# A change to a kernel

A Trainium2 kernel in Tile. Each change is traced through the code before it is run; then its result is given, and at the end why.

## The inputs

From the reference program:

~~~python
D_MODEL = 1024
BATCH = 1
SEQ = 1024
DEPTH = 1
DEC_BATCH = 1
DEC_SEQ = 32
PAST_LEN = 512
CHUNK = 64
N_PREV_CHUNKS = 8
BAND_PAST = N_PREV_CHUNKS * CHUNK
BAND = BAND_PAST + CHUNK
HEAD_DIM = 64
D_MIX = D_MODEL
D_A = D_MIX // 2
D_B = D_MIX - D_A
N_HEADS_A = D_A // HEAD_DIM
N_HEADS_B = D_B // HEAD_DIM
REL_CLIP = 128
SB_BLOCK = 128
D_PLE = 256
RMS_EPS = 1e-6
D_IN = 4 * D_A + 4 * D_B
ATTN_SCALE = HEAD_DIM ** -0.5
NEG_INF = -1e30
SPLIT_IDX = [int(v) for v in np.cumsum([D_A] * 4 + [D_B] * 4)[:-1]]
kernel_name = "hybrid_band_stickbreaking_stream_step"
_drawn_inputs = setup_inputs
def setup_inputs(seed: int = 0) -> dict:
    key = jax.random.key(seed)
    ks = jax.random.split(key, 16)
    f32 = jnp.float32
    la = min(BAND_PAST, PAST_LEN)
    nrm = lambda k, shape: jax.random.normal(k, shape, f32)
    return {
        "x_prompt": nrm(ks[0], (BATCH, SEQ, D_MODEL)),
        "x_sample": nrm(ks[1], (DEC_BATCH, DEC_SEQ, D_MODEL)),
        "p_prompt": nrm(ks[2], (DEPTH, BATCH, SEQ, D_PLE)),
        "p_sample": nrm(ks[3], (DEPTH, DEC_BATCH, DEC_SEQ, D_PLE)),
        "cache_a_k": nrm(ks[4], (DEPTH, DEC_BATCH, la, N_HEADS_A, HEAD_DIM)),
        "cache_a_v": nrm(ks[5], (DEPTH, DEC_BATCH, la, N_HEADS_A, HEAD_DIM)),
        "cache_b_k": nrm(ks[6], (DEPTH, DEC_BATCH, PAST_LEN, N_HEADS_B, HEAD_DIM)),
        "cache_b_v": nrm(ks[7], (DEPTH, DEC_BATCH, PAST_LEN, N_HEADS_B, HEAD_DIM)),
        "g_pre": 1.0 + 0.05 * nrm(ks[8], (DEPTH, D_MODEL)),
        "w_in": nrm(ks[9], (DEPTH, D_MODEL, D_IN)) * D_MODEL ** -0.5,
        "rel_bias": 0.1 * nrm(ks[10], (DEPTH, N_HEADS_A, 2 * REL_CLIP + 1)),
        "w_out": nrm(ks[11], (DEPTH, D_MIX, D_MODEL)) * D_MIX ** -0.5,
        "g_post": 1.0 + 0.05 * nrm(ks[12], (DEPTH, D_MODEL)),
        "w_ple": nrm(ks[13], (DEPTH, D_PLE, D_MODEL)) * D_PLE ** -0.5,
        "w_ple_gate": nrm(ks[14], (DEPTH, D_MODEL, D_MODEL)) * D_MODEL ** -0.5,
    }
def setup_inputs(seed=0):
    import zlib
    import numpy as np
    out = dict(_drawn_inputs(seed))
    spreads = {}
    factors = {'rel_bias': 6.319}
    for name, (base, spread) in spreads.items():
        noise = np.random.default_rng([zlib.crc32(name.encode()), seed]).standard_normal(out[name].shape)
        drawn = base * np.exp(spread * noise) if base else spread * noise
        out[name] = __import__('jax').numpy.asarray(drawn.astype(out[name].dtype))
    for name, factor in factors.items():
        out[name] = (out[name] * factor).astype(out[name].dtype)
    return out
~~~

## The kernel

This version passes the check below. Parts that the changes do not touch are left out, as marked.

~~~python
from contextlib import ExitStack
import concourse.bass as bass
import concourse.tile as tile
from concourse import mybir
from concourse.masks import make_identity
from concourse._compat import with_exitstack
F32 = mybir.dt.float32
F32R = mybir.dt.float32r
AF = mybir.ActivationFunctionType
ALU = mybir.AluOpType
P = 128
D = 1024
SEQ = 1024
NS = 32
T = SEQ + NS
CH = 352
NCH = 3
KD = 8
PAST = 512
HD = 64
NEG = -1e30
EPS = 1e-6
SCALE = HD ** -0.5
NT = 9
def f(ap):
    return ap.bitcast(F32)
# ... lines 27 to 33 left out
):
    nc = tc.nc
    dma = nc.sync.dma_start
    const = ctx.enter_context(tc.tile_pool(name="const", bufs=1))
    dram = ctx.enter_context(tc.tile_pool(name="scratch", bufs=1, space=bass.MemoryType.DRAM))
    ps = ctx.enter_context(tc.tile_pool(name="ps", bufs=1, space=bass.MemoryType.PSUM))
    PS_BUFS = {"mm": 2, "S": 3, "T": 2, "PV": 1}
    def psum(tag, name):
        return ps.tile([P, 512], F32, tag=tag, name=name, bufs=PS_BUFS[tag])
    o_dr = [dram.tile([8, P, 2 * P], F32, tag=f"o_dr{g}", name=f"o_dr{g}") for g in range(4)]
    os_dr = dram.tile([8, P, NS], F32, tag="os_dr", name="os_dr")
    g_dr = dram.tile([8, P, T], F32, tag="g_dr", name="g_dr")
    r_dr = dram.tile([8, 768], F32, tag="r_dr", name="r_dr")
    ple_dr = dram.tile([T, D], F32, tag="ple_dr", name="ple_dr")
    small = ctx.enter_context(tc.tile_pool(name="small", bufs=1))
    wpool = ctx.enter_context(tc.tile_pool(name="wpool", bufs=1, side="right"))
    top = ExitStack()
    hnp = top.enter_context(tc.tile_pool(name="hnp", bufs=1, side="right"))
    hnh = [hnp.tile([P, KD, CH], F32R, tag=f"hnh{c}", name=f"hnh{c}") for c in range(NCH)]
    hnl = [hnp.tile([P, KD, CH], F32R, tag=f"hnl{c}", name=f"hnl{c}") for c in range(NCH)]
    at2 = top.enter_context(tc.tile_pool(name="at2", bufs=1, side="right"))
    at_stack = ExitStack()
    ident = const.tile([P, P], F32, tag="ident", name="ident")
    make_identity(nc, ident)
    halfp = const.tile([P, 1], F32, tag="halfp", name="halfp")
    nc.gpsimd.memset(halfp, -0.5)
    maskb = const.tile([P, P], F32, tag="maskb", name="maskb")
    nc.gpsimd.memset(maskb, 0.0)
    nc.gpsimd.affine_select(
        out=maskb, in_=maskb, pattern=[[-1, P]], base=0, channel_multiplier=1,
        compare_op=ALU.is_gt, fill=NEG,
    )
    masks = const.tile([P, NS], F32, tag="masks", name="masks")
    for h in range(4):
        dma(masks[h * NS:(h + 1) * NS, :], maskb[0:NS, 0:NS])
    qsS = const.tile([P, 4, NS], F32, tag="qsS", name="qsS")
    ksS = const.tile([P, 4, NS], F32, tag="ksS", name="ksS")
    vsT = const.tile([NS, 4, P], F32, tag="vsT", name="vsT")
    at = at_stack.enter_context(tc.tile_pool(name="at", bufs=1))
    def rstd_of(ms, name, n):
        r = small.tile([P, 1], F32, tag="rstd", name=name, bufs=4)
        nc.gpsimd.tensor_scalar(r[0:n], ms[0:n], EPS, None, ALU.add)
        nc.gpsimd.tensor_tensor(r[0:n], r[0:n], halfp[0:n], ALU.pow)
        return r
    NAMES = ["qA", "kA", "vA", "gA", "qB", "kB", "vB", "gB"]
    def load_w(kind, p):
        c0 = NAMES.index(kind) * 512 + p * P
        out = []
        for kh in range(2):
            n = f"{kind}{p}_{kh}"
            raw = wpool.tile([P, 4, P], F32, tag="wr", name="wr_" + n, bufs=4)
            dma(raw, w_in[0, kh * 512:(kh + 1) * 512, c0:c0 + P].rearrange("(k p) c -> p k c", p=P))
            hi = wpool.tile([P, 4, P], F32R, tag="wh", name="wh_" + n, bufs=4)
            lo = wpool.tile([P, 4, P], F32R, tag="wl", name="wl_" + n, bufs=4)
            nc.vector.tensor_copy(hi, raw)
            nc.gpsimd.tensor_tensor(lo, raw, f(hi), ALU.subtract)
            out.append((hi, lo))
        return out
    def load_x(t):
        n = min(P, T - t * P)
        xt = at.tile([P, D], F32, tag="om", name=f"x{t}", bufs=3)
        dma(xt[0:n], x_prompt[0, t * P:t * P + n, :] if t < 8 else x_sample[0])
        return xt, n
    def norm_tile(t, xt, n, gp):
        sq = at.tile([P, D], F32, tag="be", name=f"sq{t}", bufs=3)
        ms = small.tile([P, 1], F32, tag="ms", name=f"ms{t}", bufs=4)
        nc.scalar.activation(sq[0:n], xt[0:n], AF.Square, scale=1.0 / 32.0, accum_out=ms[0:n])
        r = rstd_of(ms, f"rs{t}", n)
        nc.vector.scalar_tensor_tensor(sq[0:n], xt[0:n], r[0:n], gp[0:n], ALU.mult, ALU.mult)
        for kh in range(2):
            pt = psum("T", f"ptx{t}_{kh}")
            for k in range(4):
                nc.tensor.transpose(pt[:, k * P:k * P + n], sq[0:n, (kh * 4 + k) * P:(kh * 4 + k + 1) * P], ident[0:n, 0:n])
            src = pt.rearrange("p (k t) -> p k t", k=4)
            lo_t, end = t * P, t * P + n
            a = lo_t
            while a < end:
                c = a // CH
                b = min(end, (c + 1) * CH)
                dst = (slice(None), slice(kh * 4, kh * 4 + 4), slice(a - c * CH, b - c * CH))
                sv = src[:, :, a - lo_t:b - lo_t]
                nc.scalar.copy(hnh[c][dst], sv)
                nc.vector.tensor_tensor(hnl[c][dst], sv, f(hnh[c][dst]), ALU.subtract)
                a = b
    def bias_rows():
        rb = at.tile([8, 257], F32, tag="om", name="rb", bufs=3)
        dma(rb, rel_bias[0])
        R = at.tile([8, 768], F32, tag="be", name="R", bufs=3)
        nc.gpsimd.memset(R, 0.0)
        nc.vector.tensor_scalar(R[:, 256:768], R[:, 256:768], rb[:, 0:1], None, ALU.add)
        nc.vector.tensor_copy(R[:, 0:256], rb[:, 0:256][:, ::-1])
        dma(r_dr, R)
    def bias_src(h, rows, first, cols):
        base = r_dr[h:h + 1, 640 - first - cols:641 - first]
        return bass.AP(tensor=base.tensor, offset=base.offset, ap=[[1, rows], [1, cols]])
    KDh, KLD, Lq, V2 = {}, {}, {}, {}
    def halves(h):
        return slice(h * HD, (h + 1) * HD), slice((1 - h) * HD, (2 - h) * HD)
    def prep_k(nm, h, st):
        r, o = halves(h)
        kd = at.tile([P, SEQ], F32R, tag=f"kd{h}", name=f"kd{nm}{h}")
        kl = at.tile([P, SEQ], F32R, tag=f"kl{h}", name=f"kl{nm}{h}")
        nc.vector.tensor_copy(kd[r], st[r, 0:SEQ])
        nc.vector.tensor_tensor(kl[r], st[r, 0:SEQ], f(kd[r]), ALU.subtract)
        dma(f(kd[o]), f(kd[r]))
        dma(f(kl[o]), f(kl[r]))
        KDh[h], KLD[h] = kd, kl
    def prep_q(nm, h, st):
        r, o = halves(h)
        L = at.tile([P, SEQ], F32R, tag=f"L{h}", name=f"L{nm}{h}")
        nc.vector.tensor_copy(L[r], st[r, 0:SEQ])
        nc.vector.tensor_tensor(L[o], st[r, 0:SEQ], f(L[r]), ALU.subtract)
        Lq[h] = L
    def prep_v(nm, h, tok):
        r, o = halves(h)
        v2 = at.tile([P, 8, P], F32R, tag=f"v2{h}", name=f"v2{nm}{h}")
        nc.vector.tensor_copy(v2[:, :, r], tok[:, 0:8, r])
        nc.vector.tensor_tensor(v2[:, :, o], tok[:, 0:8, r], f(v2[:, :, r]), ALU.subtract)
        V2[h] = v2
    def sidx(ab, p):
        return (0 if ab == "A" else 4) + p
    def token_major(ab, p, src, nm, b0):
        out = at2.tile([P, NT, P], F32, tag="tok", name=f"{nm}t{ab}{p}", bufs=2)
        for g0 in range(b0, 8, 4):
            pt = psum("T", f"pt{nm}{ab}{p}_{g0}")
            for b in range(4):
                nc.tensor.transpose(pt[:, b * P:(b + 1) * P], src[:, (g0 + b) * P:(g0 + b + 1) * P], ident)
            nc.scalar.copy(out[:, g0:g0 + 4, :], pt.rearrange("p (b c) -> p b c", b=4))
        pt = psum("T", f"pt{nm}{ab}{p}_s")
        nc.tensor.transpose(pt[0:NS, 0:P], src[:, SEQ:T], ident)
        nc.scalar.copy(out[0:NS, 8, :], pt[0:NS, 0:P])
        return out
    def cache_out(ab, p, tok, o_p, o_s):
        b0 = 4 if ab == "A" else 0
        h2 = slice(2 * p, 2 * p + 2)
        dma(o_p[0, 0, :, h2, :].rearrange("(b p) h d -> p b (h d)", p=P), tok[:, b0:8, :])
        dma(o_s[0, 0, :, h2, :].rearrange("p h d -> p (h d)"), tok[0:NS, 8, :])
    src_of = {}
    def col_steps(j):
# ... lines 173 to 175 left out
        box = {}
        steps = []
        def mms(c, part):
            if part == 0:
                if c == 0:
                    ensure(j)
                    ensure(j + 1)
                    if k != "g":
                        box["st"] = at2.tile([P, T], F32, tag="stg", name=f"st{kind}{p}", bufs=3)
# ... lines 185 to 194 left out
            if k == "g":
                sg = at2.tile([P, CH], F32, tag="sg", name=f"sg{kind}{p}_{c}", bufs=2)
# ... lines 197 to 206 left out
        def after_q():
            src_of["q", ab, p] = box["st"]
            nc.gpsimd.tensor_scalar(qsS[:, n % 4, :], box["st"][:, SEQ:T], 1.0, 1.0, ALU.mult, ALU.mult)
        def after_k():
            src_of["k", ab, p] = box["st"]
            nc.gpsimd.tensor_scalar(ksS[:, n % 4, :], box["st"][:, SEQ:T], 1.0, 1.0, ALU.mult, ALU.mult)
        def out_k():
            tok = token_major(ab, p, box["st"], "k", 4 if ab == "A" else 0)
            cache_out(ab, p, tok, *((ak_p, ak_s) if ab == "A" else (bk_p, bk_s)))
        def after_v():
            tok = token_major(ab, p, box["st"], "v", 0)
            src_of["v", ab, p] = tok
            nc.gpsimd.tensor_scalar(vsT[:, n % 4, :], tok[0:NS, 8, :], 1.0, 1.0, ALU.mult, ALU.mult)
            cache_out(ab, p, tok, *((av_p, av_s) if ab == "A" else (bv_p, bv_s)))
        if k == "q":
            steps.append((0.0, after_q))
        elif k == "k":
            steps.append((0.0, after_k))
            steps.append((1.0, out_k))
        elif k == "v":
            steps.append((1.0, after_v))
        return steps
    def attention(ab, p, h):
        nm = f"{ab}{p}{h}"
        state = {}
        box = {}
        def begin():
            if ab == "A":
                bias = at2.tile([P, 640], F32, tag="bias", name=f"bias{nm}", bufs=2)
                dma(bias, bias_src(2 * p + h, P, 0, 640))
                nc.gpsimd.memset(bias[0:HD, 0:HD], NEG)
                nc.gpsimd.memset(bias[HD:P, 576:640], NEG)
                box["bias"] = bias
        def lo_block(i):
            return max(0, i - 4) if ab == "A" else 0
        def scores(i):
            L, kd, kl = Lq[h], KDh[h], KLD[h]
            b0 = lo_block(i)
            n = (i + 1 - b0) * P
            k0 = b0 * P
            cut = [0, 320, 640] if n == 640 else list(range(0, n, 512)) + [n]
            w0 = at.tile([P, SEQ + 1], F32, tag="om", name=f"om{nm}_{i}", bufs=3)
            w1 = at.tile([P, SEQ], F32, tag="be", name=f"be{nm}_{i}", bufs=3)
            pieces = []
            for j in range(len(cut) - 1):
                s = psum("S", f"S{nm}_{i}_{j}")[:, 0:cut[j + 1] - cut[j]]
                lhs = L[:, i * P:(i + 1) * P]
                ks = slice(k0 + cut[j], k0 + cut[j + 1])
                nc.tensor.matmul(s, lhs, kd[:, ks], start=True, stop=False)
                nc.tensor.matmul(s, lhs, kl[:, ks], start=False, stop=True)
                pieces.append((cut[j], cut[j + 1], s))
            if ab == "B":
                a, b, s = pieces[-1]
                dg = s[:, b - a - P:b - a]
                nc.vector.tensor_tensor(dg, dg, maskb, ALU.add)
                nc.gpsimd.memset(w0[:, n:n + 1], 1.0)
                for a, b, s in pieces:
                    nc.scalar.activation(w0[:, a:b], s, AF.Sigmoid, scale=-1.0)
                for a, b, s in pieces:
                    nc.scalar.activation(w1[:, a:b], s, AF.Sigmoid)
                rev = w0[:, 1:n + 1][:, ::-1]
                nc.vector.tensor_tensor_scan(rev, rev, rev, 1.0, ALU.mult, ALU.bypass)
                nc.gpsimd.tensor_tensor(w1[:, 0:n], w1[:, 0:n], w0[:, 1:n + 1], ALU.mult)
            else:
                m = small.tile([P, 4], F32, tag="stat", name=f"stat{nm}_{i}", bufs=6)
                for j, (a, b, s) in enumerate(pieces):
                    nc.vector.tensor_tensor_reduce(
                        w0[:, a:b], s, box["bias"][:, n - b:n - a][:, ::-1], 1.0,
                        -3e38 if j == 0 else m[:, j - 1:j], ALU.add, ALU.max, m[:, j:j + 1])
                last = len(pieces) - 1
                nc.vector.tensor_scalar(m[:, 2:3], m[:, last:last + 1], -1.0, None, ALU.mult)
                nc.scalar.activation(w1[:, 0:n], w0[:, 0:n], AF.Exp, bias=m[:, 2:3], accum_out=m[:, 3:4])
                nc.vector.reciprocal(m[:, 3:4], m[:, 3:4])
                nc.gpsimd.tensor_scalar(w1[:, 0:n], w1[:, 0:n], m[:, 3:4], 1.0, ALU.mult, ALU.mult)
            state[i] = w1
        wT = {}
        def weights_t(i):
            g, q = i // 2, (i % 2) * P
            gb = lo_block(2 * g)
            if i % 2 == 0:
                ng = 2 * g + 2 - gb
                wT[g] = [
                    (at.tile([P, 4, 2 * P], F32R, tag="wTh", name=f"wTh{nm}_{g}_{j}", bufs=4),
                     at.tile([P, 4, 2 * P], F32R, tag="wTl", name=f"wTl{nm}_{g}_{j}", bufs=4))
                    for j in range((ng + 3) // 4)
                ]
            b0 = lo_block(i)
            w1 = state.pop(i)
            b = b0
            while b <= i:
                j = (b - gb) // 4
                e = min(i + 1, gb + 4 * (j + 1))
                m = e - b
                pt = psum("T", f"ptw{nm}_{i}_{j}")
                for x in range(m):
                    nc.tensor.transpose(pt[:, x * P:(x + 1) * P], w1[:, (b - b0 + x) * P:(b - b0 + x + 1) * P], ident)
                hi, lo = wT[g][j]
                o = b - gb - 4 * j
                src = pt[:, 0:m * P].rearrange("p (b c) -> p b c", b=m)
                nc.scalar.copy(hi[:, o:o + m, q:q + P], src)
                nc.vector.tensor_tensor(lo[:, o:o + m, q:q + P], src, f(hi[:, o:o + m, q:q + P]), ALU.subtract)
                b = e
        def values(g):
            v2 = V2[h]
            gb = lo_block(2 * g)
            acc = psum("PV", f"PV{nm}_{g}")[:, 0:2 * P]
            order = [2 * g] + [b for b in range(gb, 2 * g + 2) if b != 2 * g]
            n = 0
# ... lines 315 to 324 left out
            ot = at.tile([P, 2 * P], F32, tag="ot", name=f"ot{nm}_{g}", bufs=3)
# ... lines 326 to 328 left out
        def cost(i):
            return i + 1 - lo_block(i)
# ... lines 331 to 337 left out
    def sample_attention(ab, gi):
        nm = f"s{ab}{gi}"
# ... lines 340 to 343 left out
        NK = PAST + NS
        bx = {}
        def load():
            Kc = at.tile([P, 4, 256], F32, tag="be", name="Kc" + nm, bufs=3)
            dma(Kc, ck[0, 0, :, h4, :].rearrange("(b p) h d -> p b (h d)", p=P))
            if ab == "A":
                bias = at2.tile([P, NK], F32, tag="bias", name="bias" + nm, bufs=2)
                for h in range(4):
                    dma(bias[h * NS:(h + 1) * NS, :], bias_src(4 * gi + h, NS, 0, NK))
                bx["bias"] = bias
            bx["Kc"] = Kc
        def queries():
            Qf = at.tile([P, 2, P], F32, tag="ot", name="Qf" + nm, bufs=3)
            Qh = at.tile([P, 2, P], F32R, tag="ot", name="Qh" + nm, bufs=3)
            Ql = at.tile([P, 2, P], F32R, tag="ot", name="Ql" + nm, bufs=3)
# ... lines 359 to 365 left out
            Kh = at.tile([P, 2, PAST], F32R, tag="wTh", name="Kh" + nm, bufs=4)
            Kl = at.tile([P, 2, PAST], F32R, tag="wTl", name="Kl" + nm, bufs=4)
            Knh = small.tile([P, 2, NS], F32R, tag="Knh", name="Knh" + nm)
            Knl = small.tile([P, 2, NS], F32R, tag="Knl", name="Knl" + nm)
# ... lines 370 to 379 left out
        def scores():
# ... lines 381 to 390 left out
            w0 = at.tile([P, SEQ + 1], F32, tag="om", name="w0" + nm, bufs=3)
            w1 = at.tile([P, SEQ], F32, tag="be", name="w1" + nm, bufs=3)
# ... lines 393 to 403 left out
            else:
                m = small.tile([P, 4], F32, tag="stat", name="stat" + nm, bufs=6)
# ... lines 406 to 414 left out
            Vc = at.tile([P, 4, 256], F32, tag="be", name="Vc" + nm, bufs=3)
            dma(Vc, cv[0, 0, :, h4, :].rearrange("(b p) h d -> p b (h d)", p=P))
            bx["Vc"] = Vc
        def weights():
            w1 = bx["w1"]
            wh = at.tile([P, 5, P], F32R, tag="wTh", name="wh" + nm, bufs=4)
            wl = at.tile([P, 5, P], F32R, tag="wTl", name="wl" + nm, bufs=4)
# ... lines 422 to 431 left out
            Vh = at.tile([P, 4, 256], F32R, tag="wTh", name="Vh" + nm, bufs=4)
            Vl = at.tile([P, 4, 256], F32R, tag="wTl", name="Vl" + nm, bufs=4)
            Vnh = small.tile([NS, 256], F32R, tag="Vnh", name="Vnh" + nm)
            Vnl = small.tile([NS, 256], F32R, tag="Vnl", name="Vnl" + nm)
# ... lines 436 to 441 left out
        def values():
# ... lines 443 to 447 left out
                        nc.tensor.matmul(acc, bx[w][:, b, :], bx["V" + v][:, b, :], start=(n == 0), stop=False)
# ... lines 449 to 451 left out
            Dg = small.tile([NS, 256], F32, tag="sD", name="D" + nm)
# ... lines 453 to 456 left out
        def out():
            pt = psum("T", f"pto{nm}")
            for a in range(2):
                nc.tensor.transpose(pt[:, a * NS:(a + 1) * NS], bx["Dg"][:, a * P:(a + 1) * P], ident[0:NS, 0:NS])
            Os = small.tile([P, 2, NS], F32, tag="sO", name="O" + nm)
            nc.vector.tensor_copy(Os, pt[:, 0:2 * NS].rearrange("p (a q) -> p a q", a=2))
            for a in range(2):
                dma(os_dr[s0 + a], Os[:, a, :])
        return [(0.0, load), (0.9, queries), (2.0, scores), (0.5, weights), (1.6, values), (0.2, out)]
    def load_square(src, k, hi, lo, nm, cols):
        raw = wpool.tile([P, 512], F32, tag="wr", name=f"{nm}r{k}_{cols.start}", bufs=4)
        dma(raw, src[0, k * P:(k + 1) * P, cols])
        nc.vector.tensor_copy(hi, raw)
        eng = nc.gpsimd if k % 2 else nc.vector
        eng.tensor_tensor(lo, raw, f(hi), ALU.subtract)
    HALF = [slice(0, 512), slice(512, 1024)]
    def rows_of(t):
        return t * P, min(P, T - t * P)
    def ple_steps(fa):
        W = {}
        def weights():
            for k in range(2):
                for q in range(2):
                    hi = wpool.tile([P, 512], F32R, tag="wh", name=f"wph{k}{q}", bufs=4)
                    lo = wpool.tile([P, 512], F32R, tag="wl", name=f"wpl{k}{q}", bufs=4)
                    load_square(w_ple, k, hi, lo, "wp", HALF[q])
                    W[k, q] = (hi, lo)
        box = {}
        def inputs(t):
            t0, n = rows_of(t)
            pp = fa.tile([P, 256], F32, tag="pp", name=f"pp{t}")
            dma(pp[0:n], p_prompt[0, 0, t0:t0 + n, :] if t < 8 else p_sample[0, 0])
            pt = psum("T", f"ptp{t}")
            for k in range(2):
                nc.tensor.transpose(pt[:, k * P:k * P + n], pp[0:n, k * P:(k + 1) * P], ident[0:n, 0:n])
            src = pt[:, 0:256].rearrange("p (k t) -> p k t", k=2)[:, :, 0:n]
            ph = fa.tile([P, 2, P], F32R, tag="ph", name=f"ph{t}")
            pl = fa.tile([P, 2, P], F32R, tag="pl", name=f"pl{t}")
            nc.scalar.copy(ph[:, :, 0:n], src)
            nc.vector.tensor_tensor(pl[:, :, 0:n], src, f(ph[:, :, 0:n]), ALU.subtract)
            out = fa.tile([P, D], F32, tag="h1", name=f"ple{t}", bufs=2)
            box[t] = (ph, pl, out)
        def product(t, q):
            t0, n = rows_of(t)
            ph, pl, out = box[t]
            acc = psum("mm", f"ple{t}_{q}")[0:n]
            i = 0
            for k in range(2):
                hi, lo = W[k, q]
                for a, b in ((ph, hi), (ph, lo), (pl, hi)):
                    nc.tensor.matmul(acc, a[:, k, 0:n], b, start=(i == 0), stop=(i == 5))
                    i += 1
            nc.scalar.copy(out[0:n, HALF[q]], acc)
            if q == 1:
                dma(ple_dr[t0:t0 + n, :], out[0:n])
        steps = [(0.0, weights)]
        for t in range(NT):
            steps.append((0.2, lambda t=t: inputs(t)))
            for q in range(2):
                steps.append((1.3, lambda t=t, q=q: product(t, q)))
        return steps
# ... lines 518 to 522 left out
    for n in range(-1, 7):
        a = len(order)
        ab, p = pairs[n + 1]
        order += [(k + ab, p) for k in "kqv"]
        for _ in range(share.get(n, 0)):
            order.append(gates.pop(0))
        span.append((a, len(order)))
    loaded = {}
    def ensure(j):
        if j < len(order) and j not in loaded:
            loaded[j] = load_w(*order[j])
    done = set()
    prep = {}
    for n, (ab, p) in enumerate(pairs):
        for h in range(2):
            for k, fn in (("k", prep_k), ("q", prep_q), ("v", prep_v)):
                prep[n, h, k] = lambda ab=ab, p=p, h=h, k=k, fn=fn: fn(f"{ab}{p}", h, src_of[k, ab, p])
    def prepare():
        for key in list(prep):
            n, h, k = key
            before = ("V", n - 1, h, 3) if k == "v" else ("S", n - 1, h, 7)
            if (k, *pairs[n]) in src_of and (n == 0 or before in done):
                prep.pop(key)()
    def attention_stream():
        units = [(n, h, i) for n in range(8) for h in range(2) for i in range(8)]
        heads = {(n, h): attention(*pairs[n], h) for n in range(8) for h in range(2)}
        seq = {n: [] for n in range(8)}
        def put(n, key, at_n):
            m, h = key[0], key[1]
            t, fn = heads[m, h][key[2:]]
            name = (key[2], m, h, key[3] if len(key) > 3 else 0)
            def run():
                fn()
                done.add(name)
            need = None
            if key[2] == "S" and key[3] == 0:
                need = [(m, h, "k"), (m, h, "q")]
            if key[2] == "V" and key[3] == 0:
                need = [(m, h, "v")]
            seq[at_n].append((t, run, need))
        for u in range(len(units) + 3):
            at_n = units[min(u, len(units) - 1)][0]
            if u >= 2:
                at_n = units[min(u - 2, len(units) - 1)][0]
            if u < len(units):
                n, h, i = units[u]
                if i == 0:
                    put(n, (n, h, "B"), at_n)
                put(n, (n, h, "S", i), at_n)
            if 2 <= u < len(units) + 2:
                n, h, i = units[u - 2]
                put(n, (n, h, "T", i), at_n)
            if 3 <= u:
                n, h, i = units[u - 3]
                if i % 2 == 1:
                    put(n, (n, h, "V", i // 2), at_n)
        return seq
    def weave(att, den):
        ta = sum(x[0] for x in att) or 1.0
        td = sum(x[0] for x in den) or 1.0
        ia = idn = 0
        pa = pd = 0.0
        while ia < len(att) or idn < len(den):
            take_a = ia < len(att) and (idn >= len(den) or pa / ta <= pd / td)
            if take_a and att[ia][2] and any(x in prep for x in att[ia][2]):
                assert idn < len(den)
                take_a = False
            if take_a:
                att[ia][1]()
                pa += att[ia][0]
                ia += 1
            else:
                den[idn][1]()
                pd += den[idn][0]
                idn += 1
            prepare()
    def with_sample(att, steps):
        out = list(att)
        gap = max(1, (len(att) - 6) // len(steps))
        for x, st in reversed(list(enumerate(steps))):
            out.insert(4 + x * gap, (st[0], st[1], None))
        return out
    GPRE = at.tile([P, D], F32, tag="wTl", name="gpre", bufs=4)
    xs = {}
    for t in range(3):
        xs[t] = load_x(t)
        if t == 0:
            dma(GPRE, g_pre[0:1, :].to_broadcast([P, D]))
    ensure(0)
    for t in range(3):
# ... lines 613 to 615 left out
    for c in range(NCH):
# ... lines 617 to 619 left out
        for j in range(2):
            for st in first[j][4 * c:4 * c + 4]:
                st[1]()
    bias_rows()
    for j in range(2):
        for st in first[j][12:]:
            st[1]()
            prepare()
    for st in first[2]:
        st[1]()
        prepare()
    seq = attention_stream()
    for n in range(7):
        den = []
        for j in range(*span[n + 1]):
            den += col_steps(j)
        att = seq[n]
        if n % 2 == 1:
            att = with_sample(att, sample_attention(pairs[n][0], pairs[n][1] // 2))
        weave(att, den)
    top.close()
    fa = ctx.enter_context(tc.tile_pool(name="fa", bufs=1, side="right"))
    woh = fa.tile([P, KD, D], F32R, tag="woh", name="woh")
    wol = fa.tile([P, KD, D], F32R, tag="wol", name="wol")
    GP = fa.tile([P, D], F32, tag="GP", name="GP")
    def load_wo():
        for k in range(KD):
            for q in range(2):
                load_square(w_out, k, woh[:, k, HALF[q]], wol[:, k, HALF[q]], "wo", HALF[q])
    den = ple_steps(fa)
    den[3:3] = [(0.0, load_wo), (0.0, lambda: dma(GP, g_post[0:1, :].to_broadcast([P, D])))]
    weave(with_sample(seq[7], sample_attention("B", 1)), den)
    at_stack.close()
    fb = ctx.enter_context(tc.tile_pool(name="fb", bufs=1))
    wgh = fb.tile([P, KD, D], F32R, tag="wgh", name="wgh")
    wgl = fb.tile([P, KD, D], F32R, tag="wgl", name="wgl")
    def out_load(t):
        t0, n = rows_of(t)
        oT = fa.tile([P, KD, P], F32, tag="oT", name=f"oT{t}", bufs=2)
        gT = fa.tile([P, KD, P], F32, tag="gT", name=f"gT{t}", bufs=1)
        osrc = o_dr[t // 2][:, :, t % 2 * P:t % 2 * P + P] if t < 8 else os_dr
        dma(oT[:, :, 0:n], osrc.rearrange("k p t -> p k t"))
        dma(gT[:, :, 0:n], g_dr[:, :, t0:t0 + n].rearrange("k p t -> p k t"))
        xt = fa.tile([P, D], F32, tag="x2", name=f"x2_{t}", bufs=2)
        dma(xt[0:n], x_prompt[0, t0:t0 + n, :] if t < 8 else x_sample[0])
        nc.gpsimd.tensor_tensor(oT[:, :, 0:n], oT[:, :, 0:n], gT[:, :, 0:n], ALU.mult)
        oh, ol = [], []
        for q in range(2):
            hi = wpool.tile([P, 4, P], F32R, tag="wh", name=f"oh{t}_{q}", bufs=4)
            lo = wpool.tile([P, 4, P], F32R, tag="wl", name=f"ol{t}_{q}", bufs=4)
            src = oT[:, q * 4:q * 4 + 4, 0:n]
            nc.vector.tensor_copy(hi[:, :, 0:n], src)
            nc.vector.tensor_tensor(lo[:, :, 0:n], src, f(hi[:, :, 0:n]), ALU.subtract)
            oh.append(hi)
            ol.append(lo)
        return xt, oh, ol
    def out_proj(t, xt, oh, ol):
        t0, n = rows_of(t)
        ys = []
        ms = small.tile([P, 2], F32, tag="ms2", name=f"ms2_{t}", bufs=2)
        h1 = fa.tile([P, D], F32, tag="h1", name=f"h1_{t}", bufs=2)
        for q in range(2):
            y = psum("mm", f"y{t}_{q}")[0:n]
            i = 0
            for k in range(KD):
                for a, b in ((oh, woh), (oh, wol), (ol, woh)):
                    nc.tensor.matmul(y, a[k // 4][:, k % 4, 0:n], b[:, k, HALF[q]], start=(i == 0), stop=(i == 23))
                    i += 1
            nc.scalar.activation(h1[0:n, HALF[q]], y, AF.Square, scale=1.0 / 32.0, accum_out=ms[0:n, q:q + 1])
            ys.append(y)
        nc.gpsimd.tensor_tensor(ms[0:n, 0:1], ms[0:n, 0:1], ms[0:n, 1:2], ALU.add)
        r = rstd_of(ms[:, 0:1], f"r2_{t}", n)
        for q in range(2):
            nc.vector.scalar_tensor_tensor(h1[0:n, HALF[q]], ys[q], r[0:n], GP[0:n, HALF[q]], ALU.mult, ALU.mult)
            nc.gpsimd.tensor_tensor(h1[0:n, HALF[q]], h1[0:n, HALF[q]], xt[0:n, HALF[q]], ALU.add)
        return h1
    def gate_out(t, h1):
        t0, n = rows_of(t)
        hh = fb.tile([P, KD, P], F32R, tag="hh", name=f"hh{t}")
        hl = fb.tile([P, KD, P], F32R, tag="hl", name=f"hl{t}")
        for q in range(2):
            pt = psum("T", f"pth{t}_{q}")
            for k in range(4):
                nc.tensor.transpose(pt[:, k * P:k * P + n], h1[0:n, (q * 4 + k) * P:(q * 4 + k + 1) * P], ident[0:n, 0:n])
            src = pt.rearrange("p (k t) -> p k t", k=4)[:, :, 0:n]
            ks = slice(q * 4, q * 4 + 4)
            nc.scalar.copy(hh[:, ks, 0:n], src)
            nc.vector.tensor_tensor(hl[:, ks, 0:n], src, f(hh[:, ks, 0:n]), ALU.subtract)
        ot = fb.tile([P, D], F32, tag="o2", name=f"o2_{t}", bufs=2)
        pl = fb.tile([P, D], F32, tag="pl2", name=f"pl2_{t}", bufs=1)
        dma(pl[0:n], ple_dr[t0:t0 + n, :])
        for q in range(2):
            gt = psum("S", f"gt{t}_{q}")[0:n]
            i = 0
            for k in range(KD):
                for a, b in ((hh, wgh), (hh, wgl), (hl, wgh)):
                    nc.tensor.matmul(gt, a[:, k, 0:n], b[:, k, HALF[q]], start=(i == 0), stop=(i == 23))
                    i += 1
            nc.scalar.activation(ot[0:n, HALF[q]], gt, AF.Sigmoid)
            nc.vector.tensor_tensor(ot[0:n, HALF[q]], ot[0:n, HALF[q]], pl[0:n, HALF[q]], ALU.mult)
            nc.gpsimd.tensor_tensor(ot[0:n, HALF[q]], ot[0:n, HALF[q]], h1[0:n, HALF[q]], ALU.add)
        dma(y_p[0, t0:t0 + n, :] if t < 8 else y_s[0], ot[0:n])
    tiles = [0, 1, 2, 3, 8, 4, 5, 6, 7]
    nxt = out_load(tiles[0])
    for k in range(KD):
        for q in range(2):
            load_square(w_gate, k, wgh[:, k, HALF[q]], wgl[:, k, HALF[q]], "wg", HALF[q])
    prev = None
    for x, t in enumerate(tiles):
        cur = nxt
        if x + 1 < NT:
            nxt = out_load(tiles[x + 1])
        h1 = out_proj(t, *cur)
        if prev is not None:
            gate_out(*prev)
        prev = (t, h1)
    gate_out(*prev)
_INS = [
    "x_prompt", "x_sample", "p_prompt", "p_sample",
    "cache_a_k", "cache_a_v", "cache_b_k", "cache_b_v",
    "g_pre", "w_in", "rel_bias", "w_out", "g_post", "w_ple", "w_ple_gate",
]
_OUTS = [
# ... lines 743 to 748 left out
def kernel(**inputs):
# ... lines 750 to 752 left out
    from concourse.bass_utils import run_bass_kernel_spmd as _run
    nc = _bacc.Bacc("TRN2", target_bir_lowering=False, num_devices=1, dynamic_dma_scratch_size=1024)
    arrays, args = {}, []
    for name in _INS:
        a = _np.ascontiguousarray(inputs[name])
        arrays[f"in_{name}_dram"] = a
        args.append(nc.dram_tensor(f"in_{name}_dram", a.shape, mybir.dt.from_np(a.dtype), kind="ExternalInput").ap())
    for i, shape in enumerate(_OUTS):
        args.append(nc.dram_tensor(f"out_{i}_dram", shape, F32, kind="ExternalOutput").ap())
    with _tile.TileContext(nc) as tc:
        stream_step(tc, *args)
    r = _run(nc, [arrays], core_ids=[0])
    return tuple(r.results[0][f"out_{i}_dram"] for i in range(len(_OUTS)))
~~~

## The check

Each version is built for the chip and then run in the instruction-level simulator with its race detector on. The run must end, and the outputs must be finite and agree with the reference within bounds. A version can fail by a data race, a semaphore race, a deadlock, NaN or inf, wrong values, a read of memory that it has not written, or a refusal by the build. The simulator fills memory that was never written with NaN and refuses most reads of bytes that still belong to an earlier tile. Tile gives a tile its slot at its first write; tiles of one tag take their slots in the order in which the code first writes them, while other ready work may be reordered; a deadlock over slots is found when the kernel is built.

## Change 1, to the kernel above

~~~diff
--- before.py
+++ after.py
@@ -69,7 +69,9 @@
     qsS = const.tile([P, 4, NS], F32, tag="qsS", name="qsS")
     ksS = const.tile([P, 4, NS], F32, tag="ksS", name="ksS")
     vsT = const.tile([NS, 4, P], F32, tag="vsT", name="vsT")
+    at0 = ctx.enter_context(tc.tile_pool(name="at0", bufs=1))
     at = at_stack.enter_context(tc.tile_pool(name="at", bufs=1))
+    opnd = [at0, at]
     def rstd_of(ms, name, n):
         r = small.tile([P, 1], F32, tag="rstd", name=name, bufs=4)
         nc.gpsimd.tensor_scalar(r[0:n], ms[0:n], EPS, None, ALU.add)
@@ -131,8 +133,8 @@
         return slice(h * HD, (h + 1) * HD), slice((1 - h) * HD, (2 - h) * HD)
     def prep_k(nm, h, st):
         r, o = halves(h)
-        kd = at.tile([P, SEQ], F32R, tag=f"kd{h}", name=f"kd{nm}{h}")
-        kl = at.tile([P, SEQ], F32R, tag=f"kl{h}", name=f"kl{nm}{h}")
+        kd = opnd[h].tile([P, SEQ], F32R, tag=f"kd{h}", name=f"kd{nm}{h}")
+        kl = opnd[h].tile([P, SEQ], F32R, tag=f"kl{h}", name=f"kl{nm}{h}")
         nc.vector.tensor_copy(kd[r], st[r, 0:SEQ])
         nc.vector.tensor_tensor(kl[r], st[r, 0:SEQ], f(kd[r]), ALU.subtract)
         dma(f(kd[o]), f(kd[r]))
@@ -140,13 +142,13 @@
         KDh[h], KLD[h] = kd, kl
     def prep_q(nm, h, st):
         r, o = halves(h)
-        L = at.tile([P, SEQ], F32R, tag=f"L{h}", name=f"L{nm}{h}")
+        L = opnd[h].tile([P, SEQ], F32R, tag=f"L{h}", name=f"L{nm}{h}")
         nc.vector.tensor_copy(L[r], st[r, 0:SEQ])
         nc.vector.tensor_tensor(L[o], st[r, 0:SEQ], f(L[r]), ALU.subtract)
         Lq[h] = L
     def prep_v(nm, h, tok):
         r, o = halves(h)
-        v2 = at.tile([P, 8, P], F32R, tag=f"v2{h}", name=f"v2{nm}{h}")
+        v2 = opnd[h].tile([P, 8, P], F32R, tag=f"v2{h}", name=f"v2{nm}{h}")
         nc.vector.tensor_copy(v2[:, :, r], tok[:, 0:8, r])
         nc.vector.tensor_tensor(v2[:, :, o], tok[:, 0:8, r], f(v2[:, :, r]), ALU.subtract)
         V2[h] = v2
@@ -244,7 +246,7 @@
             b0 = lo_block(i)
             n = (i + 1 - b0) * P
             k0 = b0 * P
-            cut = [0, 320, 640] if n == 640 else list(range(0, n, 512)) + [n]
+            cut = [0, n] if n <= 512 else [0, n // 2, n]
             w0 = at.tile([P, SEQ + 1], F32, tag="om", name=f"om{nm}_{i}", bufs=3)
             w1 = at.tile([P, SEQ], F32, tag="be", name=f"be{nm}_{i}", bufs=3)
             pieces = []
@@ -283,7 +285,7 @@
         def weights_t(i):
             g, q = i // 2, (i % 2) * P
             gb = lo_block(2 * g)
-            if i % 2 == 0:
+            if g not in wT:
                 ng = 2 * g + 2 - gb
                 wT[g] = [
                     (at.tile([P, 4, 2 * P], F32R, tag="wTh", name=f"wTh{nm}_{g}_{j}", bufs=4),
@@ -544,7 +546,9 @@
             if (k, *pairs[n]) in src_of and (n == 0 or before in done):
                 prep.pop(key)()
     def attention_stream():
-        units = [(n, h, i) for n in range(8) for h in range(2) for i in range(8)]
+        units = [(n, h, i) for n in range(8) for h in range(2)
+                 for i in (range(7, -1, -1) if (n, h) == (7, 1) else range(8))]
+        first_i = {(n, h): 7 if (n, h) == (7, 1) else 0 for n in range(8) for h in range(2)}
         heads = {(n, h): attention(*pairs[n], h) for n in range(8) for h in range(2)}
         seq = {n: [] for n in range(8)}
         def put(n, key, at_n):
@@ -555,9 +559,9 @@
                 fn()
                 done.add(name)
             need = None
-            if key[2] == "S" and key[3] == 0:
+            if key[2] == "S" and key[3] == first_i[m, h]:
                 need = [(m, h, "k"), (m, h, "q")]
-            if key[2] == "V" and key[3] == 0:
+            if key[2] == "V" and key[3] == first_i[m, h] // 2:
                 need = [(m, h, "v")]
             seq[at_n].append((t, run, need))
         for u in range(len(units) + 3):
@@ -566,7 +570,7 @@
                 at_n = units[min(u - 2, len(units) - 1)][0]
             if u < len(units):
                 n, h, i = units[u]
-                if i == 0:
+                if i == first_i[n, h]:
                     put(n, (n, h, "B"), at_n)
                 put(n, (n, h, "S", i), at_n)
             if 2 <= u < len(units) + 2:
@@ -574,7 +578,7 @@
                 put(n, (n, h, "T", i), at_n)
             if 3 <= u:
                 n, h, i = units[u - 3]
-                if i % 2 == 1:
+                if i % 2 != first_i[n, h] % 2:
                     put(n, (n, h, "V", i // 2), at_n)
         return seq
     def weave(att, den):
@@ -596,11 +600,11 @@
                 pd += den[idn][0]
                 idn += 1
             prepare()
+    SAMPLE_AT = [1, 11, 16, 24, 30, 35]
     def with_sample(att, steps):
         out = list(att)
-        gap = max(1, (len(att) - 6) // len(steps))
-        for x, st in reversed(list(enumerate(steps))):
-            out.insert(4 + x * gap, (st[0], st[1], None))
+        for at_, st in reversed(list(zip(SAMPLE_AT, steps))):
+            out.insert(at_, (st[0], st[1], None))
         return out
     GPRE = at.tile([P, D], F32, tag="wTl", name="gpre", bufs=4)
     xs = {}
@@ -647,93 +651,122 @@
             for q in range(2):
                 load_square(w_out, k, woh[:, k, HALF[q]], wol[:, k, HALF[q]], "wo", HALF[q])
     den = ple_steps(fa)
-    den[3:3] = [(0.0, load_wo), (0.0, lambda: dma(GP, g_post[0:1, :].to_broadcast([P, D])))]
+    den[1:1] = [(8.0, lambda: None)]
+    den[5:5] = [(0.0, load_wo), (0.0, lambda: dma(GP, g_post[0:1, :].to_broadcast([P, D])))]
     weave(with_sample(seq[7], sample_attention("B", 1)), den)
     at_stack.close()
     fb = ctx.enter_context(tc.tile_pool(name="fb", bufs=1))
     wgh = fb.tile([P, KD, D], F32R, tag="wgh", name="wgh")
     wgl = fb.tile([P, KD, D], F32R, tag="wgl", name="wgl")
+    TILES = [7, 6, 5, 8, 4, 3, 2, 1, 0]
+    par = {t: x % 2 for x, t in enumerate(TILES)}
+    def put_parts(hl, q, src, n):
+        up = hl[0][q][:, :, 0:n]
+        dn = hl[0][q][:, :, n:2 * n] if n < P else hl[1][q][:, :, 0:n]
+        nc.scalar.copy(up, src)
+        nc.vector.tensor_tensor(dn, src, f(up), ALU.subtract)
+    def product(acc_tag, name, hl, W, n, cols):
+        wh, wl = W
+        if n == P:
+            acc = psum(acc_tag, name)[:, 0:cols.stop - cols.start]
+            ops = ((hl[0], wh), (hl[0], wl), (hl[1], wh))
+            m = P
+        else:
+            acc = psum(acc_tag, name)[0:2 * n, 0:cols.stop - cols.start]
+            ops = ((hl[0], wh), (hl[0], wl))
+            m = 2 * n
+        i, last = 0, KD * len(ops) - 1
+        for k in range(KD):
+            for a, b in ops:
+                nc.tensor.matmul(acc, a[k // 4][:, k % 4, 0:m], b[:, k, cols], start=(i == 0), stop=(i == last))
+                i += 1
+        return acc
+    def joined(acc, pool, name, n):
+        if n == P:
+            return acc
+        y = pool.tile([P, 512], F32, tag="join", name=name, bufs=1)
+        nc.scalar.copy(y[0:n], acc[n:2 * n])
+        nc.vector.tensor_tensor(y[0:n], acc[0:n], y[0:n], ALU.add)
+        return y[0:n]
     def out_load(t):
         t0, n = rows_of(t)
         oT = fa.tile([P, KD, P], F32, tag="oT", name=f"oT{t}", bufs=2)
-        gT = fa.tile([P, KD, P], F32, tag="gT", name=f"gT{t}", bufs=1)
         osrc = o_dr[t // 2][:, :, t % 2 * P:t % 2 * P + P] if t < 8 else os_dr
         dma(oT[:, :, 0:n], osrc.rearrange("k p t -> p k t"))
-        dma(gT[:, :, 0:n], g_dr[:, :, t0:t0 + n].rearrange("k p t -> p k t"))
         xt = fa.tile([P, D], F32, tag="x2", name=f"x2_{t}", bufs=2)
         dma(xt[0:n], x_prompt[0, t0:t0 + n, :] if t < 8 else x_sample[0])
-        nc.gpsimd.tensor_tensor(oT[:, :, 0:n], oT[:, :, 0:n], gT[:, :, 0:n], ALU.mult)
-        oh, ol = [], []
+        tags = (("kd0", "kl0"), ("L0", "v20"))[par[t]]
+        both = [at0.tile([P, KD, P], F32R, tag=tg, name=f"o{tg}_{t}") for tg in tags]
+        hl = [[x[:, 0:4, :], x[:, 4:8, :]] for x in both]
         for q in range(2):
-            hi = wpool.tile([P, 4, P], F32R, tag="wh", name=f"oh{t}_{q}", bufs=4)
-            lo = wpool.tile([P, 4, P], F32R, tag="wl", name=f"ol{t}_{q}", bufs=4)
-            src = oT[:, q * 4:q * 4 + 4, 0:n]
-            nc.vector.tensor_copy(hi[:, :, 0:n], src)
-            nc.vector.tensor_tensor(lo[:, :, 0:n], src, f(hi[:, :, 0:n]), ALU.subtract)
-            oh.append(hi)
-            ol.append(lo)
-        return xt, oh, ol
-    def out_proj(t, xt, oh, ol):
+            ks = slice(q * 4, q * 4 + 4)
+            gT = fa.tile([P, 4, P], F32, tag="gT", name=f"gT{t}_{q}", bufs=1)
+            dma(gT[:, :, 0:n], g_dr[ks, :, t0:t0 + n].rearrange("k p t -> p k t"))
+            nc.gpsimd.tensor_tensor(oT[:, ks, 0:n], oT[:, ks, 0:n], gT[:, :, 0:n], ALU.mult)
+            put_parts(hl, q, oT[:, ks, 0:n], n)
+        return xt, hl
+    class Tile:
+        pass
+    def out_half(o, t, q, xt, hl):
         t0, n = rows_of(t)
-        ys = []
-        ms = small.tile([P, 2], F32, tag="ms2", name=f"ms2_{t}", bufs=2)
-        h1 = fa.tile([P, D], F32, tag="h1", name=f"h1_{t}", bufs=2)
+        if q == 0:
+            o.ms = small.tile([P, 2], F32, tag="ms2", name=f"ms2_{t}", bufs=2)
+            o.h1 = fa.tile([P, D], F32, tag="h1", name=f"h1_{t}", bufs=2)
+            o.y = []
+        y = product("mm", f"y{t}_{q}", hl, (woh, wol), n, HALF[q])
+        y = joined(y, fb, f"yj{t}_{q}", n)
+        nc.scalar.activation(o.h1[0:n, HALF[q]], y, AF.Square, scale=1.0 / 32.0, accum_out=o.ms[0:n, q:q + 1])
+        o.y.append(y)
+        if q == 0:
+            return
+        nc.gpsimd.tensor_tensor(o.ms[0:n, 0:1], o.ms[0:n, 0:1], o.ms[0:n, 1:2], ALU.add)
+        r = rstd_of(o.ms[:, 0:1], f"r2_{t}", n)
         for q in range(2):
-            y = psum("mm", f"y{t}_{q}")[0:n]
-            i = 0
-            for k in range(KD):
-                for a, b in ((oh, woh), (oh, wol), (ol, woh)):
-                    nc.tensor.matmul(y, a[k // 4][:, k % 4, 0:n], b[:, k, HALF[q]], start=(i == 0), stop=(i == 23))
-                    i += 1
-            nc.scalar.activation(h1[0:n, HALF[q]], y, AF.Square, scale=1.0 / 32.0, accum_out=ms[0:n, q:q + 1])
-            ys.append(y)
-        nc.gpsimd.tensor_tensor(ms[0:n, 0:1], ms[0:n, 0:1], ms[0:n, 1:2], ALU.add)
-        r = rstd_of(ms[:, 0:1], f"r2_{t}", n)
-        for q in range(2):
-            nc.vector.scalar_tensor_tensor(h1[0:n, HALF[q]], ys[q], r[0:n], GP[0:n, HALF[q]], ALU.mult, ALU.mult)
-            nc.gpsimd.tensor_tensor(h1[0:n, HALF[q]], h1[0:n, HALF[q]], xt[0:n, HALF[q]], ALU.add)
-        return h1
-    def gate_out(t, h1):
+            nc.vector.scalar_tensor_tensor(o.h1[0:n, HALF[q]], o.y[q], r[0:n], GP[0:n, HALF[q]], ALU.mult, ALU.mult)
+            nc.gpsimd.tensor_tensor(o.h1[0:n, HALF[q]], o.h1[0:n, HALF[q]], xt[0:n, HALF[q]], ALU.add)
+    def turn(o, t):
         t0, n = rows_of(t)
-        hh = fb.tile([P, KD, P], F32R, tag="hh", name=f"hh{t}")
-        hl = fb.tile([P, KD, P], F32R, tag="hl", name=f"hl{t}")
+        o.pl = fb.tile([P, D], F32, tag="pl2", name=f"pl2_{t}", bufs=1)
+        dma(o.pl[0:n], ple_dr[t0:t0 + n, :])
+        o.parts = [[wpool.tile([P, 4, P], F32R, tag=tg, name=f"h{tg}{t}_{q}", bufs=4) for q in range(2)] for tg in ("wh", "wl")]
         for q in range(2):
             pt = psum("T", f"pth{t}_{q}")
             for k in range(4):
-                nc.tensor.transpose(pt[:, k * P:k * P + n], h1[0:n, (q * 4 + k) * P:(q * 4 + k + 1) * P], ident[0:n, 0:n])
+                nc.tensor.transpose(pt[:, k * P:k * P + n], o.h1[0:n, (q * 4 + k) * P:(q * 4 + k + 1) * P], ident[0:n, 0:n])
             src = pt.rearrange("p (k t) -> p k t", k=4)[:, :, 0:n]
-            ks = slice(q * 4, q * 4 + 4)
-            nc.scalar.copy(hh[:, ks, 0:n], src)
-            nc.vector.tensor_tensor(hl[:, ks, 0:n], src, f(hh[:, ks, 0:n]), ALU.subtract)
-        ot = fb.tile([P, D], F32, tag="o2", name=f"o2_{t}", bufs=2)
-        pl = fb.tile([P, D], F32, tag="pl2", name=f"pl2_{t}", bufs=1)
-        dma(pl[0:n], ple_dr[t0:t0 + n, :])
-        for q in range(2):
-            gt = psum("S", f"gt{t}_{q}")[0:n]
-            i = 0
-            for k in range(KD):
-                for a, b in ((hh, wgh), (hh, wgl), (hl, wgh)):
-                    nc.tensor.matmul(gt, a[:, k, 0:n], b[:, k, HALF[q]], start=(i == 0), stop=(i == 23))
-                    i += 1
-            nc.scalar.activation(ot[0:n, HALF[q]], gt, AF.Sigmoid)
-            nc.vector.tensor_tensor(ot[0:n, HALF[q]], ot[0:n, HALF[q]], pl[0:n, HALF[q]], ALU.mult)
-            nc.gpsimd.tensor_tensor(ot[0:n, HALF[q]], ot[0:n, HALF[q]], h1[0:n, HALF[q]], ALU.add)
-        dma(y_p[0, t0:t0 + n, :] if t < 8 else y_s[0], ot[0:n])
-    tiles = [0, 1, 2, 3, 8, 4, 5, 6, 7]
-    nxt = out_load(tiles[0])
+            put_parts(o.parts, q, src, n)
+    def gate_out(o, t, last):
+        t0, n = rows_of(t)
+        step = 256 if last else 512
+        for c0 in range(0, D, step):
+            cols = slice(c0, c0 + step)
+            ot = fb.tile([P, 512], F32, tag="o2", name=f"o2_{t}_{c0}", bufs=3)[0:n, 0:step]
+            gt = product("S", f"gt{t}_{c0}", o.parts, (wgh, wgl), n, cols)
+            gt = joined(gt, fb, f"gj{t}_{c0}", n)
+            nc.scalar.activation(ot, gt, AF.Sigmoid)
+            nc.vector.tensor_tensor(ot, ot, o.pl[0:n, cols], ALU.mult)
+            eng = nc.vector if last else nc.gpsimd
+            eng.tensor_tensor(ot, ot, o.h1[0:n, cols], ALU.add)
+            dma(y_p[0, t0:t0 + n, cols] if t < 8 else y_s[0][:, cols], ot)
+    nxt = out_load(TILES[0])
     for k in range(KD):
         for q in range(2):
             load_square(w_gate, k, wgh[:, k, HALF[q]], wgl[:, k, HALF[q]], "wg", HALF[q])
     prev = None
-    for x, t in enumerate(tiles):
+    for x, t in enumerate(TILES):
         cur = nxt
         if x + 1 < NT:
-            nxt = out_load(tiles[x + 1])
-        h1 = out_proj(t, *cur)
+            nxt = out_load(TILES[x + 1])
+        o = Tile()
+        out_half(o, t, 0, *cur)
         if prev is not None:
-            gate_out(*prev)
-        prev = (t, h1)
-    gate_out(*prev)
+            turn(*prev)
+        out_half(o, t, 1, *cur)
+        if prev is not None:
+            gate_out(*prev, False)
+        prev = (o, t)
+    turn(*prev)
+    gate_out(*prev, True)
 _INS = [
     "x_prompt", "x_sample", "p_prompt", "p_sample",
     "cache_a_k", "cache_a_v", "cache_b_k", "cache_b_v",
~~~

### Trace

1. The diff, hunk by hunk.
   - New pool `at0` (bufs=1), opened on `ctx` before `at`. Tags kd0, kl0, L0 and v20 move to it through `opnd[h]`; h=1 stays in `at`.
   - `cut` becomes `[0, n]` or `[0, n // 2, n]`. This touches PSUM tag S.
   - `weights_t` creates `wT[g]` on `g not in wT`.
   - `attention_stream` runs unit (7, 1) with i from 7 down to 0. `first_i` drives B, the needs and the V placement.
   - `with_sample` uses the fixed positions 1, 11, 16, 24, 30, 35.
   - `den` of the last pair gets a no-op of weight 8, and `load_wo` moves two places later.
   - The tail changes: TILES order, `put_parts`, `product`, `joined` (tag "join", bufs=1), operands in `at0` tags, gT halved, `out_half`, `turn`, and `gate_out` with 512 or 256 columns and o2 bufs=3.

2. Pool lifetimes. Does `at_stack.close()` free anything the tail uses? `at0` was entered on `ctx` before `at`, so closing `at` releases the later pool only. `fb` then opens above `at0`. The tail's `at0.tile(..., tag=tg)` is in a live pool. `[P, KD, P]` F32R is 4096 bytes, the size of kd0, kl0, L0 and v20.

3. Space in the tail, in bytes per partition, from printed tiles with small ones padded to 32.
   - const: 512+32+512+128+512+512+2048 = 4256.
   - small: 128+128+192+64+256+256+1024+1024+1024+256 = 4352.
   - wpool: 3 x 4 x 2048 = 24576.
   - fa: 65536+4096+1024+1024+1024+8192+8192+2048+8192 = 99328.
   - at0: 16384.
   - fb: 65536+2048+6144+4096 = 77824.
   - The sum is 226720. The Trainium skill's SBUF page gives 224 KiB = 229376 active; with `dynamic_dma_scratch_size=1024` set aside, about 228,200 remain. The margin is about 1,500 bytes, so the printed tiles fit. Small tiles on unseen lines are not counted.

4. `cut`. n=640 gives [0, 320, 640] and n=1024 gives pieces of 512. n=768 gives 384 and 384, and n=896 gives 448 and 448. Each piece is at most 512 fp32, one bank. The last piece is at least 128 wide, so `dg = s[:, b - a - P:b - a]` stays inside it. The A branch has at most two pieces, so `m[:, 2:3]` is not overlaid.

5. Reversed head (7, 1). The first unit is i=7: B, then S7 with needs k and q. T7 creates `wT[3]` (gb=0, ng=8, two pairs), then T6 finds g=3 present. V is put when `i % 2 != first_i % 2`, so after even i: V3 follows T6, V0 follows T0. The v need sits on key 7 // 2 = 3, the first V. For other heads `first_i` is 0 and V follows odd i, as before. `prepare` asks for ("S", n-1, h, 7) and ("V", n-1, h, 3) with n-1 at most 6, so the reversed head is never a predecessor. The body of `values` is partly left out, so what it does with `wT[g]` cannot be judged.

6. Sample steps. Their order load, queries, scores, weights, values, out is kept, because insertion runs from the largest index down. Each odd pair's list holds tens of entries, so index 35 is inside or near its end. In `den`, entry 0 is `weights`, 1 the no-op, 2 to 4 are tile 0, then `load_wo`. `W` is filled before the first product reads it.

7. Full tiles in the tail, t=7, par 0. `out_load` writes kd0 (hi) and kl0 (lo) over 128 columns, and `product` runs 8 x 3 = 24 matmuls, with start at 0 and stop at 23. The next tile uses L0 and v20. `turn` takes wh and wl, two slots each out of 4, and `gate_out` reads them before the turn after next. h1 has two slots: the third allocation waits for the first tile's `gate_out`, which is emitted earlier. gT has one slot; its second DMA waits only for the first multiply.

8. Small tile, t=8, n=32. `put_parts` writes hi into columns 0:32 and lo into 32:64 of `hl[0]`. `product` uses m=64, so every stationary column read was written. Rows 0:32 hold hi x (wh+wl) and rows 32:64 hold lo x (wh+wl); adding the halves gives the product plus the small lo x wl term. In `joined`, ScalarE copies `acc[n:2 * n]`, starting at partition 32, into SBUF; VectorE then adds one PSUM and one SBUF operand. The Trainium skill's PSUM page limits VectorE to one PSUM tensor input, which this meets.

9. Does the one-slot "join" tag suffice for t=8?
   - In `out_half(o, 8, 0)`, `joined(y, fb, "yj8_0", 32)` allocates tag "join" with bufs=1. The first write is `nc.scalar.copy(y[0:n], acc[n:2 * n])`. The view is kept by `o.y.append(y)`.
   - In `out_half(o, 8, 1)`, `joined` asks for "yj8_1" with the same tag in the same pool. Its first write needs the slot of yj8_0.
   - yj8_0 is released after its last reader, the q=0 trip of `scalar_tensor_tensor(..., o.y[q], r[0:n], ...)`.
   - That instruction needs `r`, from `rstd_of(o.ms[:, 0:1], ...)`, after `ms[0:n, 0:1]` is added to `ms[0:n, 1:2]`.
   - `ms[0:n, 1:2]` is the `accum_out` of the q=1 Square activation, which reads yj8_1.

   The ring is: yj8_1's copy waits for the release of yj8_0; that waits for the scaling; that waits for `r`; that waits for the Square of yj8_1; that waits for the copy.

10. Can anything open the ring? For n == P, `joined` returns `acc` and both halves sit in tag mm with 2 slots, so seven other tiles hide the problem. Between the two halves of t=8 only `turn` of tile 5 runs, which has no "join" tile. Reordering cannot help, since every edge is a data or slot dependency. `TILES` holds 8 at index 3, so the case is always traced.

11. The gate for t=8. `gj8_0` is read by its Sigmoid at once and not kept; `gj8_512` can then take the slot. No ring arises there. For the last tile, 256-column pieces with o2 bufs=3 rotate after each store.

12. Weighing. The space margin is narrow but positive over the printed tiles, and the reordered head closes on its needs. The join ring on t=8 holds under every schedule and concerns slots, so the forecast is that slot assignment at build time finds no way to place yj8_1 and reports a deadlock.

Verdict before the run: it deadlocks (chance of passing: 3 in 100).

### Result

The version deadlocked.

~~~text
DeadlockException: Deadlock detected!
Tile x2_3_9153 (needed by I-9154, InstDMACopy from kernel.py::697) is waiting for a slot of tag 'x2' of pool 'fa' (bufs=2); all of that tag's slots are held by x2_4_9005, x2_8_8847.
Tile okd0_2_9303 (needed by I-9308, InstTensorCopy from kernel.py::666) is waiting for a slot of tag 'kd0' of pool 'at0' (bufs=1); all of that tag's slots are held by okd0_4_9007.
Tile yj8_1_9079 (needed by I-9080, InstTensorCopy from kernel.py::688) is waiting for a slot of tag 'join' of pool 'fb' (bufs=1); all of that tag's slots are held by yj8_0_9038.
Tile oT0_9615 (needed by I-9616, InstDMACopy from kernel.py::695) is waiting for a slot of tag 'oT' of pool 'fa' (bufs=2); all of that tag's slots are held by oT1_9457, oT2_9299.
Tile oL0_1_9461 (needed by I-9466, InstTensorCopy from kernel.py::666) is waiting for a slot of tag 'L0' of pool 'at0' (bufs=1); all of that tag's slots are held by oL0_3_9155.
Tile gT0_1_9626 (needed by I-9627, InstDMACopy from kernel.py::704) is waiting for a slot of tag 'gT' of pool 'fa' (bufs=1); all of that tag's slots are held by gT0_0_9621.
Tile pl2_4_9343 (needed by I-9344, InstDMACopy from kernel.py::730) is waiting for a slot of tag 'pl2' of pool 'fb' (bufs=1); all of that tag's slots are held by pl2_8_9195.
Tile y4_1_9215 (needed by I-9216, InstMatmult from kernel.py::681) is waiting for a slot of tag 'mm' of pool 'ps' (bufs=2); all of that tag's slots are held by y4_0_9169, y8_1_9062.
If the tiles on a line above must be live at the same time, raise bufs= for their tag or give some of them another tag.
  line 795, in kernel: with _tile.TileContext(nc) as tc:
~~~

## Trying a fix

Step 9 found this fault: the message's `yj8_1_9079` waits at line 688 for the one `join` slot of pool `fb`, held by `yj8_0_9038`. Both halves need slots at once; `wpool` tag `wr` offers four, while a second `join` slot exceeds step 3's margin of about 1,500 bytes.

~~~diff
--- before.py
+++ after.py
@@ -685,5 +685,5 @@
         if n == P:
             return acc
-        y = pool.tile([P, 512], F32, tag="join", name=name, bufs=1)
+        y = pool.tile([P, 512], F32, tag="wr", name=name, bufs=4)
         nc.scalar.copy(y[0:n], acc[n:2 * n])
         nc.vector.tensor_tensor(y[0:n], acc[0:n], y[0:n], ALU.add)
@@ -715,5 +715,5 @@
             o.y = []
         y = product("mm", f"y{t}_{q}", hl, (woh, wol), n, HALF[q])
-        y = joined(y, fb, f"yj{t}_{q}", n)
+        y = joined(y, wpool, f"yj{t}_{q}", n)
         nc.scalar.activation(o.h1[0:n, HALF[q]], y, AF.Square, scale=1.0 / 32.0, accum_out=o.ms[0:n, q:q + 1])
         o.y.append(y)
@@ -743,5 +743,5 @@
             ot = fb.tile([P, 512], F32, tag="o2", name=f"o2_{t}_{c0}", bufs=3)[0:n, 0:step]
             gt = product("S", f"gt{t}_{c0}", o.parts, (wgh, wgl), n, cols)
-            gt = joined(gt, fb, f"gj{t}_{c0}", n)
+            gt = joined(gt, wpool, f"gj{t}_{c0}", n)
             nc.scalar.activation(ot, gt, AF.Sigmoid)
             nc.vector.tensor_tensor(ot, ot, o.pl[0:n, cols], ALU.mult)
~~~

Both halves of tile 8 can now be live, so the ring opens. The `wr` tiles of `w_gate` come earlier and are freed by their split, which needs nothing from tile 8; only four joined tiles follow. Each fits the 2048-byte slot, and `fb` shrinks by 2048 bytes. A race or wrong value that the deadlock hid, or a fault in the left-out `values` lines under the reversed head, remains the risk, judged small. Chance of passing: 87 in 100.

The patched version passed the check.

The pass confirms that the wait on `join` was the fault, and no second fault shows in the check; the patched version was not run on a chip. The patch cures the ring and keeps all the rest of the change; the joined tiles now share four `wr` slots with the `w_gate` loads. A second `join` slot would also open the ring, but by step 3's count it exceeds the margin.

## Why change 1 failed

The code decides this: a tag needs at least as many slots as its tiles that must be alive together. In `out_half` the scaling of the first half needs a sum over both halves, so `o.y` holds both until then. Before the change, each `y` was a PSUM tile of tag "mm", and its two slots held both halves on every tile, t=8 included.

On a chip. The build stops while the instructions are being ordered, so no program exists and nothing reaches a chip.

The trace in hindsight. The forecast was right, by the right cause. Step 9 decided it. Step 10 is false in "seven other tiles hide the problem": TILES has nine entries and only t=8 has n=32, so eight tiles take the `n == P` return. The sums of step 3 recount to 226720 and a margin of about 1,500. Steps 3 and 5 rest partly on unseen lines: small tiles not counted, and the body of `values`. The patched version keeps the reversed head and lowers the printed total by 2048 bytes to 224672. Its pass settles the doubt over `values` for the check; over space it settles only the smaller total.

To carry over. When a helper returns a tile, compare its tag's `bufs` with the number of its results that the caller must keep alive together, and follow each shape that takes the allocating branch, as t=8 does here, through to the last read of the first result.
